# A change to a kernel

A Trainium2 kernel in raw Bass. Each change is traced through the code before it is run; then its result is given, and at the end why.

## The inputs

From the reference program:

~~~python
D_MODEL = 1024
BATCH = 1
SEQ = 512
DEPTH = 1
DEC_BATCH = 8
DEC_SEQ = 1
PAST_LEN = 2048
PAGE_SIZE = 128
H_A = 4
DK_A = 128
DV_A = 128
W_QK_A = H_A * DK_A
W_V_A = H_A * DV_A
C_CONV = 2 * W_QK_A + W_V_A
CONV_W = 4
CHUNK = 64
H_B = 8
HD_B = 64
W_B = H_B * HD_B
MOBA_BLOCK = 256
MOBA_TOPK = 3
Q_BLOCK = 64
ROPE_THETA = 500000.0
ROT_DIM = HD_B // 4
D_FF = 4 * D_MODEL
EPS = 1e-6
SPLIT_SIZES = (C_CONV, W_V_A, H_A, H_A, W_B, W_B, W_B, D_MODEL, D_MODEL)
N_IN = C_CONV + W_V_A + 2 * H_A + 3 * W_B + 2 * D_MODEL
F32 = jnp.float32
kernel_name = 'hybrid_gated_delta_moba_step'
_drawn_inputs = setup_inputs
def setup_inputs(seed: int = 0) -> dict:
    key = jax.random.key(seed)
    keys = jax.random.split(key, 20)
    n_pages = PAST_LEN // PAGE_SIZE
    n_pool = (DEC_BATCH * n_pages * 5) // 4
    def normal(k, shape, scale):
        return jax.random.normal(k, shape, F32) * scale
    def gain(k, shape):
        return 1.0 + normal(k, shape, 0.02)
    perm = jax.random.permutation(keys[4], n_pool)
    page_table = perm[:DEC_BATCH * n_pages].reshape(DEC_BATCH, n_pages).astype(jnp.int32)
    dt = jnp.exp(jax.random.uniform(keys[9], (DEPTH, H_A), F32, math.log(1e-3), math.log(1e-1)))
    return {
        'x_prompt': normal(keys[0], (BATCH, SEQ, D_MODEL), 1.0),
        'x_sample': normal(keys[1], (DEC_BATCH, DEC_SEQ, D_MODEL), 1.0),
        'cache_k': normal(keys[2], (DEPTH, n_pool, PAGE_SIZE, H_B, HD_B), 1.0),
        'cache_v': normal(keys[3], (DEPTH, n_pool, PAGE_SIZE, H_B, HD_B), 1.0),
        'page_table': page_table,
        'state_delta': normal(keys[5], (DEPTH, DEC_BATCH, H_A, DK_A, DV_A), 0.05),
        'state_conv': normal(keys[6], (DEPTH, DEC_BATCH, CONV_W - 1, C_CONV), 1.0),
        'norm1_w': gain(keys[7], (DEPTH, D_MODEL)),
        'w_in': normal(keys[8], (DEPTH, D_MODEL, N_IN), D_MODEL ** -0.5),
        'conv_w': normal(keys[10], (DEPTH, CONV_W, C_CONV), CONV_W ** -0.5),
        'a_log': jnp.log(jax.random.uniform(keys[11], (DEPTH, H_A), F32, 1.0, 16.0)),
        'dt_bias': dt + jnp.log(-jnp.expm1(-dt)),
        'delta_norm_w': gain(keys[12], (DEPTH, DV_A)),
        'w_proj_a': normal(keys[13], (DEPTH, W_V_A, D_MODEL), W_V_A ** -0.5),
        'w_proj_b': normal(keys[14], (DEPTH, W_B, D_MODEL), W_B ** -0.5),
        'w_out': normal(keys[15], (DEPTH, D_MODEL, D_MODEL), D_MODEL ** -0.5),
        'norm2_w': gain(keys[16], (DEPTH, D_MODEL)),
        'w_up': normal(keys[17], (DEPTH, D_MODEL, D_FF), D_MODEL ** -0.5),
        'w_down': normal(keys[18], (DEPTH, D_FF, D_MODEL), D_FF ** -0.5),
        'norm_f_w': gain(keys[19], (D_MODEL,)),
    }
def setup_inputs(seed=0):
    import zlib
    import numpy as np
    out = dict(_drawn_inputs(seed))
    spreads = {}
    factors = {'delta_norm_w': 65.478,
     'norm2_w': 9.353,
     'norm_f_w': 23.397,
     'cache_k': 4.447,
     'cache_v': 4.073}
    for name, (base, spread) in spreads.items():
        noise = np.random.default_rng([zlib.crc32(name.encode()), seed]).standard_normal(out[name].shape)
        drawn = base * np.exp(spread * noise) if base else spread * noise
        out[name] = jnp.asarray(drawn.astype(out[name].dtype))
    for name, factor in factors.items():
        out[name] = (out[name] * factor).astype(out[name].dtype)
    return out
~~~

## The kernel

This version passes the check below. Parts that the changes do not touch are left out, as marked.

~~~python
from contextlib import ExitStack
import numpy as np
import concourse.bass as bass
from concourse import mybir
ALU = mybir.AluOpType
ACT = mybir.ActivationFunctionType
AX = mybir.AxisListType
F32 = mybir.dt.float32
F32R = mybir.dt.float32r
I32 = mybir.dt.int32
U8 = mybir.dt.uint8
P = 128
# ... lines 13 to 15 left out
NT = SEQ + NS
KT = DM // P
# ... lines 18 to 43 left out
U_GATE = N1
U_MERGE = U_GATE + 16
U_OUT = U_MERGE + 8
U_MLP = U_OUT + 8
NU = U_MLP + 64
K_ID, K_ONE, K_TRI, K_PAST, K_LT8, K_ROPE = 0, 128, 256, 384, 896, 960
K_PAGE = K_ROPE + 5 * ROT
K_PICK = K_PAGE + HB
K_N = K_PICK + 4
LEVELS = 7
TILES = (4, 0, 1, 2, 3)
SPLIT_ORDER = (0, 2, 1, 3, 4, 6, 5, 7)
STAGES = (["sums", "decays", "turn", "products", "start"]
          + [f"{part}{lv}" for lv in range(1, LEVELS) for part in ("left", "right")]
          + ["inverse_k", "new_v", "new_state", "normalise", "turn_out", "keep_out"])
LAG = 4
def delta_order():
    slots = [[(stage, c) for c in range(p, NCH, 2) for stage in STAGES] for p in range(2)]
    n = len(slots[0])
    order = []
    for i in range(n + LAG):
        if i < n:
            order.append(slots[0][i])
        if i >= LAG:
            order.append(slots[1][i - LAG])
    return order
GROUPS = NS * NPAGE // 2
ROUNDS = GROUPS // 2
U_C, U_Z, U_TURN = 13, 25, 7
S_ROWS = 98
NC12, NWOVEN = U_Z - U_C, N1 - U_C
def keys_in_unit(u):
    return 2 if 7 <= u < 12 else 0
# ... lines 77 to 89 stand in the diff
                     ("sm_oms", 13), ("sel_turn", 15), ("sel_red", 16), ("sel2_turn", 17), ("select", 18), ("bias", 20),
# ... lines 91 to 97 stand in the diff
        fill[6 + half].append(("sm_rows", half))
# ... lines 99 to 106 stand in the diff
            if r == 15:
                fill[at + 2].append(("turn_values", 0))
    return fill
R_N1, R_N2, R_CW, R_DN, R_NF, R_N = 0, 8, 16, 64, 65, 73
def constants():
    i = np.arange(P)
    c = np.zeros((P, K_N), np.float32)
    c[:, K_ID:K_ID + P] = np.eye(P)
    c[:, K_ONE:K_ONE + P] = 1.0
    c[:, K_TRI:K_TRI + P] = i[:, None] <= i[None, :]
    c[:, K_PAST + SEQ - P:K_PAST + SEQ] = np.where(i[None, :] <= i[:, None], 0.0, -BIG)
    n = np.arange(8)
    c[:, K_LT8:K_LT8 + 64] = (n[None, :] < n[:, None]).reshape(1, 64)
    inv = np.exp(np.arange(HALF, dtype=np.float32) * np.float32(-2.0 * np.log(500000.0) / ROT))
    pos = np.full((5, P), PAST, np.float32)
    pos[:4] = np.arange(SEQ).reshape(4, P)
    ang = pos.T[:, :, None] * inv
    c[:, K_ROPE:K_PAGE] = np.concatenate([np.cos(ang), np.sin(ang)], -1).reshape(P, 5 * ROT)
    c[:, K_PAGE:K_PICK] = (i // 4 % HB)[:, None] == np.arange(HB)[None, :]
    c[:, K_PICK:] = ((i % 4) ^ (i // 32))[:, None] == np.arange(4)[None, :]
    m = np.zeros((P, LEVELS - 1, P), np.float32)
    for lv in range(LEVELS - 1):
        s = 1 << lv
        low = ((i[:, None] // s) % 2 == 1) & (i[None, :] // s == i[:, None] // s - 1)
        m[:, lv] = low.T if lv else low
    return c, m.reshape(P, (LEVELS - 1) * P)
class Link:
    def __init__(self, eng, sem):
# ... lines 135 to 139 left out
def hybrid_step(nc, const_f, const_m, x_prompt, x_sample, cache_k, cache_v, page_table, state_delta, state_conv,
# ... lines 141 to 148 left out
    with ExitStack() as ctx:
        pos = [16512]
        def at(name, shape, dt=F32, offset=None):
            size = int(np.prod(shape[1:])) * (1 if dt == U8 else 4)
            if offset is None:
                offset = pos[0]
                pos[0] += (size + 31) // 32 * 32
            return nc.alloc_sbuf_tensor_at(name, shape, dt, offset=offset)
# ... lines 157 to 166 left out
        gate_a = at("gate_a", [P, 8, NT], F32, ht_at)
# ... lines 168 to 235 left out
        r1 = pos[0]
        ring = at("ring", [P, 4, 2, WB], F32, r1)
        lg = at("lg", [P, NS, HB, NPAGE], F32, r1 + 16384)
        mtv = at("mtv", [P, 4, WB], F32, r1 + 20480)
        cmf = at("cmf", [P, LEVELS - 1, P], F32, r1 + 20480)
        sq_ = [at("sqb0", [P, HA, DA], F32, r1 + 20480), at("sqb1", [P, HA, DA], F32, r1 + 26624)]
        st = at("st", [P, 2, HA, DA], F32, r1 + 22528)
        tm = at("tm", [P, NCH, CC], F32, r1 + 28672)
        xin = at("xin", [P, 5, DM], F32, r1 + 28672)
        wr = at("wr", [R_N, P], F32, r1 + 28672 + 20480)
        yn = at("yn", [P, 5, DM], F32, r1 + 28672 + 20480 + 512)
        state = at("state", [P, NS * HA, DA], F32, r2)
        dbc = at("dbc", [P, DA, NS * HA], F32, r2 + 16640)
        zs = at("zs", [P, 4, NT], F32, r1 + 53248)
        mts = at("mts", [NS, 3 * WB], F32, r1 + 53248)
        mq = at("mq", [P, 2, NT], F32, r1 + 77952)
        scr = at("scr", [3 * NS, CC], F32, r1 + 70144)
        rtmp = at("rtmp", [P, 2, SEQ], F32, r1 + 28672)
        otmp = at("otmp", [NS, WB], F32, r1 + 32768)
        qt = at("qt", [P, 4, SEQ], F32, r1 + 61568)
        kt = at("kt", [P, 4, SEQ], F32, r1 + 69760)
        d0 = r1 + 61568
        qgt = at("qgt", [P, 2, HA, P], F32, d0)
        Dm = at("Dm", [P, 2, HA, P], F32, d0 + 4096)
        Em = at("Em", [P, 2, HA, P], F32, d0 + 8192)
        An = at("An", [P, 2, HA, P], F32, d0 + 12288)
        qkt = at("qkt", [P, 2, HA, P], F32, d0 + 16384)
        sts = at("sts", [P, 4, HA, DA], F32, ht_at + 4 * NT * 4)
        sts6 = at("sts6", [P, HA, DA], F32, rb_at)
        sts7 = at("sts7", [P, HA, DA], F32, ht_at + 3 * NT * 4)
        sqc = at("sqc", [P, 2 * HA, DA], F32, d0 + 16384)
        gate_b = at("gate_b", [P, 8, NT], F32, d0)
        mh = at("mh", [P, KT, NT], F32R, r1)
        ml = at("ml", [P, KT, NT], F32R, r1 + 16640)
        sga = at("sga", [P, NT], F32, r1 + 53248)
        sgb = at("sgb", [P, NT], F32, r1 + 55328)
        mx_ = at("mx_", [P, NT], F32, r1 + 57408)
        sqh = at("sqh", [P, 2, NT], F32, r1 + 33280)
        ssum = at("ssum", [P, NT], F32, r1 + 37440)
        rel = at("rel", [P, 2, NT], F32, r1 + 39520)
        uu = at("uu", [P, 2, NT], F32, r1 + 43680)
        ys = at("ys", [NS, DM], F32, r1 + 61568)
        assert r1 + 82208 <= 229376, r1 + 82208
        ps = ctx.enter_context(nc.psum_tensor("ps", [P, 8 * 512], F32))
        def bank(b, n=512, rows=P):
            return ps[0:rows, b * 512:b * 512 + n]
        def unit_ps(b):
            return ps[:, b * 1024 + 256:b * 1024 + 256 + NT]
        ident, ones = cf[:, K_ID:K_ID + P], cf[:, K_ONE:K_ONE + P]
        def sem(name):
            return ctx.enter_context(nc.semaphore(name))
        def bc(ap, shape):
            return ap.broadcast_to(shape)
        (c_landed, x_landed0, x_landed1, x_landed2, x_landed3, x_landed4, pt_landed, st_landed, stored, stored_kv,
         stored_cs, ht_kept, ht_landed, id_landed, wr_landed, qb_kept, qb_landed, qb_rest) = [sem(n) for n in (
            "c_landed", "x_landed0", "x_landed1", "x_landed2", "x_landed3", "x_landed4", "pt_landed", "st_landed",
            "stored", "stored_kv", "stored_cs", "ht_kept", "ht_landed", "id_landed", "wr_landed", "qb_kept", "qb_landed", "qb_rest")]
        x_landed = [x_landed0, x_landed1, x_landed2, x_landed3, x_landed4]
        w_landed = [sem(f"w_landed{i}") for i in range(4)]
        kv_landed = [sem(f"kv_landed{i}") for i in range(4)]
        a_own, v_own, g_own = sem("a_own"), sem("v_own"), sem("g_own")
        w_split_hi, w_split_lo, unit_done = sem("w_split_hi"), sem("w_split_lo"), sem("unit_done")
        unit_out = sem("unit_out")
        names = """x_squares eps_set x_roots y_ready y_turned ht_turned ht_out xn_ready xh_out xl_out mq_turned mt_out mts_out vn_out rope_k
# ... lines 300 to 304 left out
            on_ready on_turned on_gated ona_h_out ona_l_out bd_out sd_out gate_out mix_ready
            mh_out ml_out h_out sq2_out ssum_ready hx_h hx_l rel_out relsq_out uu_ready uh_out ul_out yt_turned
            hw_out h_half sq_half sum_half yf_sums yf_root yf_inv ys_done y_act y_dve v_scaled vb_masked vb_turned att_norm att_turned""".split()
        S = {n: sem(n) for n in names}
# ... lines 309 to 318 left out
        once_at = {name: (engine, i) for engine, steps in once.items() for i, name in enumerate(steps)}
# ... lines 320 to 328 left out
        def w_source(u):
# ... lines 330 to 334 left out
            if u < U_MERGE:
                branch, j = divmod(u - U_GATE, 8)
# ... lines 337 to 343 left out
        def load_unit(eng, u):
            if u >= 4:
                eng.wait_ge(S_lo, u - 3)
            for half, src in enumerate(w_source(u)):
# ... lines 348 to 354 left out
            act.activation(w_high[:, u % 2], w_raw[:, s], ACT.Copy).then_inc(S_hi, 1)
        def split_low(dve, u, base=0):
            dve.wait_ge(S_hi, base + (u + 1))
            dve.tensor_tensor(w_low[:, u % 2], w_raw[:, u % 4], w_high[:, u % 2].bitcast(F32),
                              ALU.subtract).then_inc(S_lo, 1)
        def product(pe, u, out, rhs_h, rhs_l, ks=range(KT), before_k=None, first=0, whole=None):
            n, last = whole or len(ks), None
            for i, k in enumerate(ks):
                if before_k is not None:
                    before_k(i)
                for w, x in ((w_high, rhs_h), (w_high, rhs_l), (w_low, rhs_h)):
                    for a, b in ((0, 256), (256, NT)):
                        last = pe.matmul(out[:, a:b], w[:, u % 2, k, :], x[:, i, a:b],
                                         start=(first + i == 0 and w is w_high and x is rhs_h),
                                         stop=(first + i == n - 1 and w is w_low), skip_group_check=True)
            return last
        def out_ps(j):
            return unit_ps((U_OUT + j) % 2 + (2 if j < 2 else 0))
        def score_bank(n, cols=512):
            return bank(4 + n % 2, cols)
        turn_bank, rows_bank = bank(6), bank(7)
        def woven_ps(m):
            return unit_ps((U_C + m) % 2)
        def turned_half(k, half):
            first = 2048 * (1 - half) + 256 * k
            return ps[:, first:first + 256]
        def token_half(ap, half):
            return ap[:, 256 * half:256 * half + 256]
# ... lines 383 to 389 stand in the diff
            return b + 1 + b // 4
        block = ctx.enter_context(nc.Block())
        @block.sync
        def _(sp):
            sp.dma_start(cf[:, 0:P], const_f[:, 0:P]).then_inc(id_landed, 16)
            sp.dma_start(xin[0:NS, 4, :], xs).then_inc(x_landed[4], 16)
            for t in range(4):
                sp.dma_start(xin[:, t, :], xp[t * P:(t + 1) * P, :]).then_inc(x_landed[t], 16)
            load_unit(sp, 0)
            load_unit(sp, 1)
            sp.dma_start(cf[:, P:], const_f[:, P:]).then_inc(c_landed, 16)
            sp.dma_start(cmf[:], const_m.rearrange("p (l c) -> p l c", l=LEVELS - 1)).then_inc(c_landed, 16)
            sp.dma_start(alog[:], bc(a_log, [P, HA])).then_inc(c_landed, 16)
            sp.dma_start(dtb[:], bc(dt_bias, [P, HA])).then_inc(c_landed, 16)
            sp.dma_start(scr[:], state_conv[0].rearrange("b i c -> (b i) c")).then_inc(c_landed, 16)
            load_unit(sp, 2)
            load_unit(sp, 3)
            sp.dma_start(pt[:], page_table.rearrange("b n -> (b n)").rearrange("(o n) -> o n", o=1)).then_inc(pt_landed, 16)
            sp.dma_start(sc_sample[0, :, 0:2, :], state_conv[0, :, 1:3, :]).then_inc(stored, 16)
            sp.wait_ge(pt_landed, 16)
            npool = cache_k.shape[1]
            def keep_queries():
                sp.wait_ge(*done("rope_q"))
                sp.dma_start(qb_dram, mts[:, 0:WB]).then_inc(qb_kept, 16)
                sp.wait_ge(qb_kept, 16)
                for first, last, landed in ((0, 1, qb_landed), (1, NS, qb_rest)):
                    sp.dma_start(qb[:, first:last].rearrange("p b c -> p (b c)"),
                                 bc(qb_dram[first:last].rearrange("(o b) c -> o (b c)", o=1), [P, (last - first) * WB]))\
# ... lines 418 to 443 left out
            for n in range(NA):
                if n and n % 2 == 0 and U_C + 5 + n // 2 < U_GATE + 4:
# ... lines 446 to 509 left out
            for i, (t, half) in enumerate(((3, 0), (3, 512), (1, 0), (1, 512))):
# ... lines 511 to 520 left out
        def _(g):
# ... lines 522 to 593 left out
            behind[KEYS_BEFORE] = U_GATE + 2
# ... lines 595 to 656 left out
        def _(act):
# ... lines 658 to 666 left out
            for i, t in enumerate(TILES):
                n = P if t < 4 else NS
                act.wait_ge(x_landed[t], 16)
                A(junk[0:n, :], xin[0:n, t, :], ACT.Square, scale=DM ** -0.5, accum_out=ss[0:n, t:t + 1])\
# ... lines 671 to 677 left out
            for half in range(2):
                act.wait_ge(S["y_turned"], 3 + 2 * half)
                for i, k in enumerate(SPLIT_ORDER):
                    act.wait_ge(S["xl_out"], KT * half + max(i, 1))
                    A(token_half(xh[:, k], half), turned_half(k, half), ACT.Copy,
                      scale=fw[:, R_N1 + k:R_N1 + k + 1]).then_inc(S["xh_out"], 1)
# ... lines 684 to 702 left out
            m_of = {u: (j if kind == "q" else 4 + j if kind == "k" else 8 + j)
                    for u, (kind, j, _) in enumerate(UNITS1) if kind in "qkv"}
            def head_out(n):
                act.wait_ge(S["qk_turned"], n + 1)
                A((qt if n < 4 else kt)[:, n % 4], bank(7), ACT.Copy, scale=ATT_SCALE if n < 4 else 1.0)\
                    .then_inc(S["qk_out"], 1)
            for u, (kind, j, _) in enumerate(UNITS1[:U_C]):
# ... lines 710 to 729 left out
                else:
                    A(baf[:], unit_ps(u % 2)[0:8, :], ACT.Copy).then_inc(unit_out, 1)
# ... lines 732 to 734 left out
                if u == 7:
                    act.wait_ge(*done("ba_out"))
                    A(beta[:], ba[:, :, 0:HA], ACT.Tanh, scale=0.5).then_inc(*did("sig_out"))
                    link(A(alog[:], alog[:], ACT.Exp))
                    act.wait_ge(*done("sp_in"))
                    link(A(gt[:], gt[:], ACT.Exp, scale=-1.0))
# ... lines 741 to 747 left out
            def conv_taps(m):
# ... lines 749 to 751 left out
                A(cvr[:, m % 2], woven_ps(m)[:, 0:SEQ], ACT.Copy, scale=fw[:, R_CW + 36 + m:R_CW + 37 + m])\
                    .then_inc(S["tap_out"], 1)
                A(tail[:, m], woven_ps(m)[:, SEQ - 3:NT], ACT.Copy).then_inc(unit_out, 1)
            def conv_tanh(m):
                act.wait_ge(S["conv_out"], m + 1)
                act.wait_ge(unit_out, U_C + m + 1)
                A(woven_ps(m)[:, 0:SEQ], cvr[:, m % 2], ACT.Tanh).then_inc(S["th_out"], 1)
            def z_tanh(m):
                act.wait_ge(unit_done, U_C + m + 1)
                A(zs[:, m - NC12], woven_ps(m), ACT.Tanh, scale=0.5).then_inc(unit_out, 1)
# ... lines 762 to 767 left out
            def exp_scores(n):
# ... lines 769 to 774 left out
                A(prob[:, n % 2, 0:N], score_bank(n, N), ACT.Exp, scale=-1.0, bias=nbias[:, n % 3:n % 3 + 1],
# ... lines 776 to 785 left out
            for n in range(NA):
# ... lines 787 to 810 left out
                if n == 26:
                    act.wait_ge(S["bd_out"], 1)
                    A(xp4[:, :, :, 0], cvs[:], ACT.Tanh).then_inc(*did("sm_tanh"))
# ... lines 814 to 822 left out
                    A(sqc[:].rearrange("p a d -> p (a d)"), tm[:, c, 0:2 * HA * DA], ACT.Square).then_inc(S["sq_out"], 1)
                if n == 3:
                    act.wait_ge(S["mt_out"], 12)
                    act.wait_ge(S["mts_out"], 12)
                    act.dma_start(v_prompt[0, 0].rearrange("(t p) h d -> p t (h d)", p=P), mtv[:])\
                        .then_inc(stored_kv, 16)
                    act.dma_start(v_sample[0].rearrange("b s h d -> (b s) (h d)"), mts[:, 2 * WB:])\
                        .then_inc(stored_kv, 16)
                if h == TURN_AT and q_t >= 1:
                    attention_high(q_t - 1)
            act.wait_ge(*done("sm_sums"))
            A(bank(4, 64), bank(4, 64), ACT.Sqrt, bias=eps[:])
            act.wait_ge(S["sq_red"], NCH)
            A(qks[:], qks[:], ACT.Sqrt, bias=eps[:]).then_inc(*did("ssr_out"))
            A(ss[:, 0:1], eps[:], ACT.Tanh)
            act.wait_ge(S["k_scaled"], 1)
            for i, scaled in ((0, "q_scaled"), (1, "k_scaled")):
                for h in range(HA):
                    part = tm[:, 1, i * 512 + h * DA:i * 512 + (h + 1) * DA]
                    last = A(part, part, ACT.Copy, scale=qks[:, 1, HA * i + h:HA * i + h + 1])
                last.then_inc(S[scaled], 1)
            act.wait_ge(S["pt_turned"], NA)
            act.wait_ge(S["att_pv"], NA)
            act.wait_ge(S["tm_turned"], NC12)
            def gate(n):
                u = U_GATE + n
                if n < 12:
                    load_unit(act, u + 4)
                act.wait_ge(unit_done, u + 1)
                if n == 3:
                    act.wait_ge(*done("sm_kv1"))
                A((gate_a if n < 8 else gate_b)[:, n % 8], gate_ps(n), ACT.Tanh, scale=0.5).then_inc(S["gate_out"], 1)
                split_high(act, u + 2)
            gate(0)
            attention_high(3)
            def by_head(ap):
                return ap.rearrange("p (h c) -> p h c", h=HA)
            def decays(c):
                p, X = c % 2, by_head(slot_banks(c % 2)[0])
                act.wait_ge(S["gb_sums"], c + 1)
                if c >= 2:
                    act.wait_ge(S["ona_l_out"], c - 1)
                A(glx[:, c, 0:HA], X[:, :, P - 1], ACT.Exp).then_inc(S["dec_in"], 1)
                for h in range(HA):
                    last = A(An[:, p, h], X[:, h], ACT.Abs, scale=-1.0, bias=gc[:, c, h:h + 1])
                last.then_inc(S["dec_in"], 1)
                act.wait_ge(S["dec_in"], 2 * c + 2)
                A(An[:, p], An[:, p], ACT.Exp, scale=-1.0).then_inc(S["dec_n"], 1)
                act.wait_ge(S["dec_n"], c + 1)
                A(glx[:, c, HA:], An[:, p, :, P - 1], ACT.Copy).then_inc(S["gl_out"], 1)
                if c < 2:
                    act.wait_ge(S["q_scaled"], c + 1)
                    for h in range(HA):
                        last = A(sq_[p][:, h], tm[:, c, h * DA:(h + 1) * DA], ACT.Copy, scale=egc[:, c, h:h + 1])
                    last.then_inc(S["qg_scaled"], 1)
            filled = delta_fill()
            for i, (stage, c) in enumerate(delta_order()):
                p, rep = c % 2, c // 2
                lv = int(stage[-1]) if stage[-1].isdigit() else 0
                n_lv = (LEVELS - 1) * rep + lv
                X, Y = (by_head(b) for b in slot_banks(p))
                if stage == "decays":
                    if c != 2:
# ... lines 886 to 925 left out
                elif stage == "keep_out":
# ... lines 927 to 930 left out
                    if c == 0:
                        A(ss[:, 0:1], eps[:], ACT.Tanh)
                for what, k in filled[i]:
                    if what == "gate" and k % 4 == 3:
                        gate(k // 4)
                    elif what == "sm_rows":
                        act.wait_ge(*done(f"sm_kv{k}"))
                        act.wait_ge(S["k_prod"], 40)
                        A(srow[:, k], bank(6 + k, 512, S_ROWS), ACT.Copy).then_inc(*did(f"sm_rows{k}"))
                    elif what == "sm_osq":
                        act.wait_ge(*done("sm_dlt"))
                        A(sn[:], so[:], ACT.Square).then_inc(*did("sm_osq"))
                    elif what == "sm_oroot":
                        act.wait_ge(*done("sm_oms"))
                        A(sn[:], sn[:], ACT.Sqrt).then_inc(*did("sm_oroot"))
                    elif what == "sm_oh":
                        act.wait_ge(*done("sm_on"))
                        A(ona_h[:, :, SEQ:NT], sn[:].rearrange("p (h b) -> p h b", h=HA), ACT.Copy).then_inc(*did("sm_oh"))
                    elif what == "lg_exp":
                        act.wait_ge(*done("lg_biased"))
                        A(lg[:], lg[:], ACT.Exp, scale=ATT_SCALE).then_inc(*did("lg_exp"))
                        A(own[:], own[:], ACT.Exp, scale=ATT_SCALE).then_inc(*did("own_exp"))
                    elif what == "tail_out":
                        act.wait_ge(*done(f"tail_turned{k}"))
                        act.wait_ge(S["k_prod"], 24)
                        A(cst[:, 512 * k:512 * k + 512], bank(6, 512, 3 + NS), ACT.Copy).then_inc(*did(f"tail_out{k}"))
                        if k == 2:
                            act.wait_ge(*done("tail_out2"))
                            act.dma_start(sc_prompt[0, 0], cst[0:3, :]).then_inc(stored_cs, 16)
                            act.dma_start(sc_sample[0, :, 2, :], cst[3:3 + NS, :]).then_inc(stored_cs, 16)
# ... lines 961 to 967 stand in the diff
            gate(15)
            for j in range(8):
                split_high(act, U_MERGE + j + 2)
                act.wait_ge(S["mix_ready"], j + 1)
                A(mh[:, j], mx_[:], ACT.Copy, scale=0.5).then_inc(S["mh_out"], 1)
            for j in range(8):
                split_high(act, U_OUT + j + 2)
                act.wait_ge(S["h_out"], j + 1)
                if j >= 2:
                    act.wait_ge(S["ssum_ready"], j - 1)
                A(sqh[:, j % 2], ht[:, j], ACT.Square).then_inc(S["sq2_out"], 1)
                A(xh[:, j], ht[:, j], ACT.Copy, scale=fw[:, R_N2 + j:R_N2 + j + 1]).then_inc(S["hx_h"], 1)
            def mlp(g, last=False):
                for i in range(16):
                    if 1 <= i <= 8:
                        act.wait_ge(S["uu_ready"], g * 8 + i)
                        A(mh[:, i - 1], uu[:, (i - 1) % 2], ACT.Copy).then_inc(S["uh_out"], 1)
                    if not (last and i >= 14):
                        split_high(act, U_MLP + i + 2, g * 16)
                    if i < 8:
                        act.wait_ge(unit_done, g * 16 + (U_MLP + i + 1))
                        A(rel[:, i % 2], unit_ps((U_MLP + i) % 2), ACT.Relu).then_inc(S["rel_out"], 1)
                        act.wait_ge(S["rel_out"], g * 8 + (i + 1))
                        A(rel[:, i % 2], rel[:, i % 2], ACT.Square).then_inc(S["relsq_out"], 1)
                    if last and i >= 8:
                        j = i - 8
                        if j >= 2:
                            act.wait_ge(S["ssum_ready"], 8 + j - 1)
# ... lines 996 to 1003 left out
                        A(hw[:, j], ht[:, j], ACT.Copy, scale=fw[:, R_NF + j:R_NF + j + 1]).then_inc(S["hw_out"], 1)
# ... lines 1005 to 1011 left out
            A(rstd[:, 0:4], ps[:, 1024:1028], ACT.Sqrt, bias=eps[:], scale=1.0 / DM).then_inc(S["yf_root"], 1)
            A(rstd[0:NS, 4:5], ps[0:NS, 1028:1029], ACT.Sqrt, bias=eps[0:NS], scale=1.0 / DM).then_inc(S["yf_root"], 1)
            act.wait_ge(S["yf_inv"], 1)
            for i, (t, turned, first) in enumerate(((0, 2, 0), (2, 4, 1024))):
                act.wait_ge(S["yt_turned"], turned)
                A(yy[:, t], ps[:, first:first + DM], ACT.Copy, scale=rstd[:, t:t + 1]).then_inc(S["y_act"], 1)
# ... lines 1018 to 1020 left out
        def _(v):
            link = Link(v, v_own)
            TT, TS, STT = v.tensor_tensor, v.tensor_scalar, v.scalar_tensor_tensor
            link(v.memset(ba[:], 0.0))
            v.memset(eps[:], EPS).then_inc(S["eps_set"], 1)
            for i, t in enumerate(TILES):
# ... lines 1027 to 1044 left out
            split_low(v, 0)
            for half in range(2):
                for i, k in enumerate(SPLIT_ORDER):
                    v.wait_ge(S["xh_out"], KT * half + i + 2)
                    STT(token_half(xl[:, k], half), turned_half(k, half), fw[:, R_N1 + k:R_N1 + k + 1],
                        token_half(xh[:, k], half).bitcast(F32), ALU.mult, ALU.subtract).then_inc(S["xl_out"], 1)
            split_low(v, 1)
# ... lines 1052 to 1089 left out
            def conv(m):
# ... lines 1091 to 1094 left out
                for back in (1, 2, 3):
                    ins = STT(c[:, back:SEQ], x[:, 0:SEQ - back], w[3 - back], c[:, back:SEQ], ALU.mult, ALU.add)
# ... lines 1097 to 1100 left out
            def conv_silu(m):
                v.wait_ge(S["th_out"], m + 1)
                v.wait_ge(S["conv_out"], m + 1)
                STT(cvr[:, m % 2], woven_ps(m)[:, 0:SEQ], 1.0, cvr[:, m % 2], ALU.add, ALU.mult)\
                    .then_inc(S["silu_out"], 1)
            def z_silu(m):
                v.wait_ge(unit_out, U_C + m + 1)
                STT(zs[:, m - NC12], zs[:, m - NC12], 1.0, woven_ps(m), ALU.add, ALU.mult)\
                    .then_inc(*did(f"z_out{m - NC12}"))
            n_red = 0
            for u, (kind, j, _) in enumerate(UNITS1[:U_C]):
                if u != 4:
                    split_low(v, u + 2)
                if u == 4:
                    v.wait_ge(S["mts_out"], 4)
                    sample_rotate().then_inc(*did("rope_q"))
                    split_low(v, u + 2)
# ... lines 1118 to 1168 left out
            for n in range(NA):
# ... lines 1170 to 1175 left out
                if n % 2 == 0 and n:
# ... lines 1177 to 1180 left out
                    split_low(v, U_C + m + 2)
# ... lines 1182 to 1207 left out
            split_low(v, U_GATE + 1)
# ... lines 1209 to 1241 left out
            def new_gated():
# ... lines 1243 to 1245 left out
                STT(sn[:].rearrange("p (h b) -> p h b", h=HA), so[:].rearrange("p (b h) -> p h b", h=HA),
# ... lines 1247 to 1312 left out
            def keep_values(b):
# ... lines 1314 to 1319 left out
                else:
                    v.wait_ge(S["vb_masked"], masked(b - 1))
                    STT(vb[:], bank(6), pick, vb[:], ALU.mult, ALU.add).then_inc(S["vb_masked"], 1)
# ... lines 1323 to 1331 left out
            for i, (stage, c) in enumerate(delta_order()):
# ... lines 1333 to 1340 left out
                elif stage == "products":
# ... lines 1342 to 1344 left out
                    for h in range(HA):
                        ins = STT(An[:, p, h], Y[:, h], nbeta[:, c, h:h + 1], An[:, p, h],
# ... lines 1347 to 1364 left out
                elif stage == "new_state":
# ... lines 1366 to 1368 left out
                    else:
# ... lines 1370 to 1372 left out
                        for h in range(HA):
                            ins = STT(st[:, (c + 1) % 2, h], st[:, c % 2, h], glx[:, c, h:h + 1],
# ... lines 1375 to 1383 left out
                elif stage == "keep_out":
                    v.wait_ge(S["on_turned"], c + 1)
                    for h in range(HA):
                        ins = STT(An[:, p, h], Y[:, h], fw[:, R_DN:R_DN + 1],
# ... lines 1388 to 1392 left out
                for what, n in filled[i]:
                    if what == "key":
                        reduce_keys(KEYS_BEFORE + n, 1)
                    elif what == "low":
                        split_low(v, U_GATE + n)
                    elif what == "sm_prep":
                        new_rows()
                    elif what == "sm_bc":
                        new_factors()
                    elif what == "sm_delta":
                        new_outputs()
                    elif what == "sm_oms":
                        new_means()
                    elif what == "sm_on":
                        new_gated()
                    elif what == "sm_onl":
                        new_low()
                    elif what == "sel_red":
                        reduce_pages()
                    elif what == "select":
                        select_blocks()
                    elif what == "lg_bias":
                        bias_scores()
                    elif what == "row_sums":
                        sum_rows()
                    elif what == "den_out":
                        denominators()
                    elif what == "mask":
# ... lines 1421 to 1430 stand in the diff
            link(v.tensor_copy(o_s[:].rearrange("p c (q b) -> p q c b", q=2), bank(7, 4 * NS).rearrange("p (q c b) -> p q c b", q=2, c=4)))
            v.wait_ge(S["vn_out"], 4)
            for hh in range(2):
                sl = slice(64 * hh, 64 * hh + 64)
                w_own = s3[sl, :].rearrange("p (b c e) -> p c b e", b=NS, e=2)[:, :, :, hh]
                w_den = s4[sl, :].rearrange("p (b c e) -> p c b e", b=NS, e=2)[:, :, :, hh]
                o4 = s5[sl, :].rearrange("p (c b) -> p c b", c=4)
                link(TT(o4, w_own, vnew_s[sl], ALU.mult))
                link(TT(o4, o4, o_s[sl], ALU.add))
                link(TT(s6[sl, :].rearrange("p (c b) -> p c b", c=4), o4, w_den, ALU.mult))
            v.wait_ge(v_own, link.n)
            v.tensor_copy(s4[:, 0:32], s6[:]).then_inc(*did("os_ready"))
            v.wait_ge(*done("os_h"))
            TT(onb_l[:, :, SEQ:NT], s4[:, 0:32].rearrange("p (c b) -> p c b", c=4), onb_h[:, :, SEQ:NT].bitcast(F32),
               ALU.subtract).then_inc(*did("os_l"))
            split_low(v, U_MERGE + 1)
            v.wait_ge(stored, 32)
            for j in range(8):
                u = U_MERGE + j
                v.wait_ge(unit_done, u + 1)
                v.wait_ge(S["gate_out"], 16)
                b = 2 * (1 - j % 2)
                link(STT(sga[:], gate_a[:, j], 1.0, unit_ps(b), ALU.add, ALU.mult))
                link(STT(sgb[:], gate_b[:, j], 1.0, unit_ps(b + 1), ALU.add, ALU.mult))
                if j >= 1:
                    v.wait_ge(S["mh_out"], j)
                TT(mx_[:], sga[:], sgb[:], ALU.add).then_inc(S["mix_ready"], 1)
                if j < 7:
                    split_low(v, u + 2)
                v.wait_ge(S["mix_ready"], j + 1)
                v.wait_ge(S["mh_out"], j + 1)
                STT(ml[:, j], mx_[:], 0.5, mh[:, j].bitcast(F32), ALU.mult, ALU.subtract).then_inc(S["ml_out"], 1)
                v.wait_ge(S["ml_out"], j + 1)
            split_low(v, U_OUT + 1)
            for j in range(8):
                v.wait_ge(unit_done, U_OUT + j + 1)
                v.wait_ge(ht_landed, 16 * (j + 1))
                TT(ht[:, j], out_ps(j), ht[:, j], ALU.add).then_inc(S["h_out"], 1)
                split_low(v, U_OUT + j + 2)
                v.wait_ge(S["sq2_out"], j + 1)
                if j == 0:
                    v.tensor_copy(ssum[:], sqh[:, 0]).then_inc(S["ssum_ready"], 1)
                else:
                    v.wait_ge(S["ssum_ready"], j)
                    TT(ssum[:], ssum[:], sqh[:, j % 2], ALU.add).then_inc(S["ssum_ready"], 1)
                v.wait_ge(S["hx_h"], j + 1)
                STT(xl[:, j], ht[:, j], fw[:, R_N2 + j:R_N2 + j + 1], xh[:, j].bitcast(F32), ALU.mult, ALU.subtract)\
                    .then_inc(S["hx_l"], 1)
            v.wait_ge(*done("ss_sums"))
            link(TS(rb[:], unit_ps(2), 1.0 / DM, EPS, ALU.mult, ALU.add))
            v.reciprocal(rb[:], rb[:]).then_inc(*did("inv_ready"))
            v.wait_ge(*done("inv_ready"))
            def mlp(g, last=False):
                for i in range(16):
                    if 1 <= i <= 8:
# ... lines 1486 to 1488 left out
                    if i >= 8:
                        j = i - 8
                        v.wait_ge(unit_done, g * 16 + (U_MLP + i + 1))
                        if last and j == 7:
                            TT(ht[:, 7, 0:256], unit_ps((U_MLP + i) % 2)[:, 0:256], ht[:, 7, 0:256], ALU.add)\
                                .then_inc(S["h_half"], 1)
                            TT(ht[:, 7, 256:NT], unit_ps((U_MLP + i) % 2)[:, 256:NT], ht[:, 7, 256:NT], ALU.add)\
                                .then_inc(S["h_out"], 1)
                        else:
                            TT(ht[:, j], unit_ps((U_MLP + i) % 2), ht[:, j], ALU.add).then_inc(S["h_out"], 1)
                    if not (last and i >= 14):
                        split_low(v, U_MLP + i + 2, g * 16)
# ... lines 1501 to 1535 left out
        def _(pe):
            mm, tr = pe.matmul, pe.transpose
            def turn4(dst_bank, srcs, n=P):
                for i, s in enumerate(srcs):
# ... lines 1540 to 1542 left out
            for i, t in enumerate(TILES):
# ... lines 1544 to 1565 left out
            def first_unit():
                pe.wait_ge(S["xl_out"], 1 + KT)
                for half, (a, b) in enumerate(((0, 256), (256, NT))):
                    for i, k in enumerate(SPLIT_ORDER):
# ... lines 1570 to 1611 left out
            for u, (kind, j, _) in enumerate(UNITS1[:U_C]):
# ... lines 1613 to 1626 left out
                else:
                    product(pe, u, unit_ps(u % 2), xh, xl, before_k=between).then_inc(unit_done, 1)
# ... lines 1629 to 1653 left out
            def gate(n, first=0, last=KT):
                u = U_GATE + n
                if first == 0:
                    pe.wait_ge(S_lo, u + 1)
                    if n < 2:
                        pe.wait_ge(*done(f"z_out{2 + n}"))
                    else:
                        pe.wait_ge(S["gate_out"], n if n < GATES_DELTA else n - 1)
                end = product(pe, u, gate_ps(n), xh[:, first:last], xl[:, first:last], range(first, last),
                              whole=KT, first=first)
                if last == KT:
                    end.then_inc(unit_done, 1)
# ... lines 1666 to 1732 left out
            gate(0, 0, 2)
            pv_prompt(NA - 1)
            gate(0, 2, 8)
            gate(1, 0, 2)
# ... lines 1737 to 1806 left out
            def value_round(n):
                b, part = divmod(n, 4)
                if n == 0:
                    pe.wait_ge(*done("lg_exp"))
                elif part == 0:
                    pe.wait_ge(S["vb_masked"], masked(b - 1))
                for g in (2 * n, 2 * n + 1):
                    pe.wait_ge(kv_landed[g % 4], 32 * (2 * NS + g // 4 + 1))
                    for i in range(2):
                        strip = 2 * (g % 2) + i
                        last = mm(bank(6)[32 * strip:32 * strip + 32, :],
                                  lg[:, b].rearrange("p h (s r) -> p r (h s)", r=4)[:, part],
                                  ring[:, g % 4, i, :], start=(part == 0), stop=(part == 3), skip_group_check=True)
                    last.then_inc(S["pv_done"], 1)
            def heads(out, pairs):
                for h in range(HA):
                    for i, (left, right) in enumerate(pairs):
# ... lines 1824 to 1835 left out
            def turn_heads(out, srcs):
                for h, src in enumerate(srcs):
# ... lines 1838 to 1840 left out
            for i, (stage, c) in enumerate(delta_order()):
# ... lines 1842 to 1847 left out
                if stage == "sums":
                    if c >= 2:
                        pe.wait_ge(S["s_out"], c - 1)
                    elif c == 0:
                        pe.wait_ge(S["gate_out"], 1)
# ... lines 1853 to 1919 left out
                    heads(Y, from_state + [(lambda h: qkt[:, p, h], lambda h: An[:, p, h])])\
                        .then_inc(S["o_sums"], 1)
                elif stage == "turn_out":
                    pe.wait_ge(S["on_ready"], c + 1)
                    turn_heads(Y, [sq_[p][:, h] for h in range(HA)]).then_inc(S["on_turned"], 1)
                for what, k in filled[i]:
                    if what == "gate":
                        gate(k // 4, 2 * (k % 4), 2 * (k % 4) + 2)
                    elif what == "sm_bcast":
                        spread_factors()
                    elif what == "sm_kv":
                        state_products(k)
                    elif what == "sm_turn":
                        turn_state_rows()
                    elif what == "sm_osum":
                        sum_outputs()
                    elif what == "sel_turn":
                        turn_scores()
                    elif what == "sel2_turn":
                        turn_pages()
                    elif what == "bias":
                        spread_bias()
                    elif what == "den":
                        sum_weights()
                    elif what == "tail":
                        turn_tail(k)
                    elif what == "round":
                        value_round(k)
# ... lines 1948 to 1964 stand in the diff
            gate(15, 4, 8)
            pe.wait_ge(*done("os_l"))
            for j in range(8):
                u, b = U_MERGE + j, 2 * (1 - j % 2)
                pe.wait_ge(S_lo, u + 1)
                if j == 1:
                    pe.wait_ge(S["gate_out"], 16)
                elif j >= 2:
                    pe.wait_ge(S["mix_ready"], j - 1)
                product(pe, u, unit_ps(b), ona_h, ona_l, range(4))
                product(pe, u, unit_ps(b + 1), onb_h, onb_l, range(4, 8)).then_inc(unit_done, 1)
            for j in range(8):
                u = U_OUT + j
                pe.wait_ge(S_lo, u + 1)
                if j >= 4:
                    pe.wait_ge(S["h_out"], j - 1)
                else:
                    pe.wait_ge(S["mix_ready"], 7 if j < 2 else 8)
                product(pe, u, out_ps(j), mh, ml,
                        before_k=(lambda k: pe.wait_ge(S["ml_out"], k + 1)) if j == 0 else None).then_inc(unit_done, 1)
            def mlp(g):
                for i in range(16):
                    u = U_MLP + i
                    pe.wait_ge(S_lo, g * 16 + (u + 1))
                    if i < 2 or i >= 10:
                        pe.wait_ge(S["h_out"], g * 8 + (7 + i if i < 2 else 8 + i - 9))
                    else:
                        pe.wait_ge(S["rel_out"], g * 8 + (i - 1))
# ... lines 1993 to 1996 left out
                    product(pe, u, unit_ps(u % 2), rh, rl, before_k=wait_u).then_inc(unit_done, 1)
                    if i == 0 and isinstance(g, int):
                        pe.wait_ge(S["ssum_ready"], 8)
                        for a, b in ((0, 256), (256, NT)):
                            last = mm(unit_ps(2)[:, a:b], ones, ssum[:, a:b], start=True, stop=True)
# ... lines 2002 to 2037 left out
def kernel(**inputs):
# ... lines 2039 to 2048 left out
    for i, shape in enumerate(_OUTS):
# ... lines 2050 to 2053 left out
~~~

## The check

Each version is built for the chip and then run in the instruction-level simulator with its race detector on. The run must end, and the outputs must be finite and agree with the reference within bounds. A version can fail by a data race, a semaphore race, a deadlock, NaN or inf, wrong values, a read of memory that it has not written, or a refusal by the build. The simulator fills memory that was never written with NaN and refuses most reads of bytes that still belong to an earlier tile.

## Change 1, to the kernel above

~~~diff
--- before.py
+++ after.py
@@ -77,13 +77,13 @@
 def keys_in_step(n):
     return 2 if n % 8 == 5 or n >= 24 and n % 2 else 1
 KEYS_BEFORE = sum(keys_in_unit(u) for u in range(U_C)) + sum(keys_in_step(n) for n in range(NA))
-ROUNDS_DELTA = 26
-GATES_DELTA = 9
+ROUND_ITEMS = (24, 27, 29, 31, 33, 38, 40, 42, 45, 48, 50, 54, 56, 58, 62, 66, 69, 72, 75, 78, 80, 81, 84, 87)
+GATES_DELTA = 10
 def delta_fill():
     fill = [[] for _ in range(len(delta_order()))]
     for i in range(GROUPS - KEYS_BEFORE):
         fill[i - (i >= 9)].append(("key", i))
-    quarters = [0, 1, 1, 2, 2, 3, 3, 6, 8, 9, 10, 11, 13, 14, 16, 17, 18, 19, 20, 21, 36, 42, 43, 45, 46, 47, 48, 82, 83, 88, 89]
+    quarters = [0, 1, 1, 2, 2, 3, 3, 6, 8, 9, 10, 11, 13, 14, 16, 17, 18, 19, 20, 21, 28, 30, 32, 39, 41, 47, 50, 55, 58, 62, 68, 72, 75, 81, 84]
     for i, at in enumerate(quarters):
         fill[at].append(("gate", 5 + i))
     for name, at in (("sm_prep", 2), ("sm_bcast", 4), ("sm_bc", 4), ("sm_turn", 8), ("sm_delta", 9), ("sm_osq", 10), ("sm_osum", 12),
@@ -91,7 +91,7 @@
                      ("lg_bias", 21), ("lg_exp", 21), ("row_sums", 22), ("den", 25), ("den_out", 26), ("sm_oroot", 36), ("sm_on", 39),
                      ("sm_oh", 40), ("sm_onl", 41)):
         fill[at].append((name, 0))
-    for u, at in ((3, 3), (4, 6), (5, 14), (6, 19), (7, 30), (8, 47), (9, 60)):
+    for u, at in ((3, 3), (4, 6), (5, 14), (6, 19), (7, 29), (8, 43), (9, 57), (10, 74)):
         fill[at].insert(0, ("low", u))
     for half in range(2):
         fill[5 + half].append(("sm_kv", half))
@@ -99,8 +99,7 @@
     for k in range(3):
         fill[11 + k].append(("tail", k))
         fill[12 + k].append(("tail_out", k))
-    for r in range(ROUNDS_DELTA):
-        at = 24 + 13 * r // 5 + (r == 24)
+    for r, at in enumerate(ROUND_ITEMS):
         fill[at].append(("round", r))
         if r % 4 == 3:
             fill[at + 1].append(("mask", r // 4))
@@ -383,7 +382,7 @@
         def mix_ps(u):
             return unit_ps(u % 2 if u else 3)
         def gate_ps(n):
-            return unit_ps(0 if 0 < n < GATES_DELTA else 1 if n == 0 else n % 2)
+            return unit_ps(0 if 0 < n < GATES_DELTA else 1 if n == 0 else (n + 1) % 2)
         def slot_banks(p):
             return bank(2 + 2 * p), bank(3 + 2 * p)
         def masked(b):
@@ -961,7 +960,7 @@
             act.wait_ge(S["s_out"], NCH)
             act.dma_start(sd_prompt[0, 0].rearrange("h d e -> d h e"), st[:, NCH % 2]).then_inc(stored, 16)
             act.wait_ge(S["ona_l_out"], NCH)
-            for n in range(9, 15):
+            for n in range(10, 15):
                 gate(n)
             act.wait_ge(*done("os_ready"))
             A(onb_h[:, :, SEQ:NT], s4[:, 0:32].rearrange("p (c b) -> p c b", c=4), ACT.Copy).then_inc(*did("os_h"))
@@ -1421,10 +1420,10 @@
                         keep_values(n)
                 if i == 0:
                     split_low(v, U_GATE + 2)
-            split_low(v, U_GATE + 10)
             split_low(v, U_GATE + 11)
+            split_low(v, U_GATE + 12)
             keep_values(6)
-            for u in range(U_GATE + 12, U_GATE + 17):
+            for u in range(U_GATE + 13, U_GATE + 17):
                 split_low(v, u)
             keep_values(7)
             v.wait_ge(S["vb_turned"], 2)
@@ -1948,17 +1947,23 @@
                     elif what == "turn_values":
                         turn_values(k)
             pe.wait_ge(S["on_gated"], NCH - 1)
-            gate(9)
+            value_round(24)
+            gate(10, 0, 6)
+            value_round(25)
+            gate(10, 6, 8)
+            gate(11, 0, 4)
             value_round(26)
-            gate(10)
+            gate(11, 4, 8)
+            gate(12, 0, 2)
             value_round(27)
-            gate(11)
+            gate(12, 2, 8)
             value_round(28)
-            gate(12)
+            gate(13, 0, 4)
             value_round(29)
-            gate(13)
+            gate(13, 4, 8)
+            gate(14, 0, 2)
             value_round(30)
-            gate(14)
+            gate(14, 2, 8)
             value_round(31)
             gate(15, 0, 4)
             turn_values(1)
~~~

### Trace

1. Hunks, in order.
 - `ROUND_ITEMS` replaces `ROUNDS_DELTA`: 24 value rounds (0 to 23) inside the delta order instead of 26. `GATES_DELTA` goes from 9 to 10. The quarters list grows from 31 to 35 and is moved (weights, `unit_ps(0)`, `gate_a`/`gate_b`).
 - "low" items move, and `(10, 74)` is added (`w_low`, `S_lo`).
 - Rounds, masks and `turn_values` take their places from `ROUND_ITEMS` (`ring`, bank 6, `vb`).
 - `gate_ps` parity becomes `(n + 1) % 2` for n >= 10.
 - The ACT tail loop starts at gate 10.
 - The Vector tail does lows 11, 12, `keep_values(6)`, 13 to 16, `keep_values(7)`.
 - The PE tail interleaves rounds 24 to 31 with partial gates 10 to 14.

2. Positions. There are 5 + 12 + 6 = 23 stages and, with four chunks, 46 entries per slot and 92 items. Slot 0 entry k >= 4 stands at 2k-4; slot 1 entry k stands at 2k+5 up to k=41, then entries 42 to 45 stand at 88 to 91. Chunk 0 `new_state` is item 34. Chunk 2: `sums` 42, `turn` 46, `products` 48, `inverse_k` 76, `new_v` 78, `new_state` 80, `normalise` 82, `turn_out` 84, `keep_out` 86. Chunk 3: `turn` 55, `inverse_k` 85, `new_v` 87, `new_state` 88, `keep_out` 91. The largest new item is mask 5 at 88, so no index leaves the list.

3. Gate quarters. `("gate", 5 + i)` with 35 entries gives k = 5 to 39. Gate 1 ends at item 1, gate 2 at 3, gate 3 at 10, gate 4 at 16, gate 5 at 20. Gate 6 stands at 21, 28, 30, 32; gate 7 at 39, 41, 47, 50; gate 8 at 55, 58, 62, 68; gate 9 at 72, 75, 81, 84. The old list ended gate 8 at 82, 83, 88, 89 and left gate 9 to the tail.

4. Can a low wait for a high that comes later? `split_low(U_GATE + u)` needs `split_high` from ACT `gate(u-2)`. Low 7 at 29 follows gate 5 (20); low 8 at 43 follows gate 6 (32); low 9 at 57 follows gate 7 (50); low 10 at 74 follows gate 8 (68). PE needs low 7 by 39, low 8 by 55, low 9 by 72. Closed. `load_unit(act, u + 4)` needs `S_lo` of unit u, which is earlier too.

5. PSUM. Gates 1 to 9 all use `unit_ps(0)` (columns 256 to 775, banks 0 and 1) and wait `S["gate_out"] >= n`, so the previous gate is evacuated. Gate 10 uses `unit_ps(1)`, banks 2 and 3, the banks of slot 0. `pe.wait_ge(S["on_gated"], NCH - 1)` puts it behind chunk 2's `keep_out`. Gate 11 uses unit 0 and waits `gate_out >= 10`, so gate 9 is out. Gate 12 uses unit 1 and waits 11; gate 15 uses unit 0 and waits 14, so gate 13 is out. Bank 6 is disjoint from all of these. Splitting a gate keeps the start flag at `first + i == 0`. Closed.

6. Rounds and masks. Round 3 at 31, mask 0 at 32, round 4 at 33; round 15 at 66, mask 3 at 67, `turn_values` 0 at 68, round 16 at 69; round 23 at 87, mask 5 at 88. Round 24 is b=6, part 0, and waits `masked(5)` = 7, provided by mask 5. The order of masks and turns is kept. The `ring` loading is left out, so its pacing is not judged.

7. Tail deadlock? Vector low 11 needs ACT gate 9 (item 84). Low 12 needs ACT gate 10, and PE reaches the end of gate 10 with low 10 alone. `keep_values(6)` needs round 27; before it PE runs `gate(12, 0, 2)`, which needs low 12, issued before `keep_values(6)`, and `gate_out >= 11`. Round 28 needs mask 6. Gate 13 needs low 13, which follows mask 6 and needs ACT gate 11. Gate 14's start needs low 14 and ACT gate 12, both reachable. `split_low(U_GATE + 16)` needs gate 14, finished after round 30. `keep_values(7)` follows, then `turn_values(1)`. No cycle.

8. Where does ACT now write the tanh? `A((gate_a if n < 8 else gate_b)[:, n % 8], gate_ps(n), ...)`. Gate 8 writes `gate_b[:, 0]`. `gate_b = at("gate_b", [P, 8, NT], F32, d0)`, so a row is 520 * 4 = 2080 bytes: gate 8 covers d0 to d0+2080, gate 9 covers d0+2080 to d0+4160. `qgt = at("qgt", [P, 2, HA, P], F32, d0)` is 4096 bytes: slot 0 is d0 to d0+2048, slot 1 is d0+2048 to d0+4096. Gate 8 therefore covers all of `qgt[:, 0]` and 32 bytes of slot 1; gate 9 covers the rest of slot 1 and 64 bytes of `Dm`.

9. Is `qgt` still live at item 68? Its name and the scaling `sq_[p]` by `egc` with `qg_scaled` make it the turned, decayed query. The read is on PE in `heads(Y, from_state + [(lambda h: qkt[:, p, h], lambda h: An[:, p, h])])`, feeding `o_sums`; the definition of `from_state` is left out, but a state term of the output takes the decayed query against the state. This product is printed just before the `turn_out` branch, and its partner operand `An` appears to carry the new values by then, so it comes after `new_v`. For chunk 2 that is item 80 or so; for chunk 3 about 88.

10. Old schedule against this: gate 8's last quarter was item 89, so its `unit_done` came behind PE's item 88 and the tanh followed the last `qgt` read. In the new schedule `unit_done` for gate 8 comes at PE item 68, and ACT writes `gate_b[:, 0]` in its item 68, between chunk 2's `turn` (46) and its output product (80). Nothing printed makes `gate` wait for `o_sums`.

11. Race or ordered overwrite? PE's gate 9 at item 72 does `pe.wait_ge(S["gate_out"], 9)`, satisfied only after gate 8's tanh has incremented. The PE read at 80 follows that wait on the same queue, so it is ordered after the ACT write: no data race, but stale queries replaced by tanh values in [-1, 1]. All are written bytes, so no NaN.

12. Gate 9's write at ACT item 84 also precedes PE's read for chunk 3 at 88. An unordered pair would be a race there. ACT takes part in chunk 2's `keep_out` (item 86) after its gate 9, Vector's `ona_l` there plausibly waits for it, and ACT's `new_v` work at item 87 precedes PE's item 88. Those waits are left out, so a race stays possible, though ordering is likelier.

13. Forecast. PSUM, split weights and the tail close. The fault is the early evacuation of gates 8 and 9 into `gate_b`, which shares bytes with live `qgt`. Chunk 2's overwrite is ordered by `gate_out`, so the delta-branch outputs for tokens 256 onward come out finite and wrong. A race on gate 9 against chunk 3 ranks second, resting on unprinted waits.

Verdict before the run: it gives wrong values (chance of passing: 10 in 100).

### Result

The version read memory that it had not written, or went out of bounds.

~~~text
RuntimeError: Attempt to read data for sbuf tensor qgt_144 (id: 101) accessed memory that's potentially conflicting with
  - gate_b_153 (line 155, 
~~~

## Trying a fix

Steps 8 to 11 found this: the bytes of `qgt_144` (id 101) belong to `gate_b_153` when they are read. Gates 8 and 9 need 4160 bytes off `d0`; `tm[:, 0]`, likely idle after chunk 0's item 40, offers 6144 and keeps the new schedule.

~~~diff
--- before.py
+++ after.py
@@ -265,4 +265,5 @@
         sqc = at("sqc", [P, 2 * HA, DA], F32, d0 + 16384)
         gate_b = at("gate_b", [P, 8, NT], F32, d0)
+        gate_c = at("gate_c", [P, 2, NT], F32, r1 + 28672)
         mh = at("mh", [P, KT, NT], F32R, r1)
         ml = at("ml", [P, KT, NT], F32R, r1 + 16640)
@@ -851,5 +852,6 @@
                 if n == 3:
                     act.wait_ge(*done("sm_kv1"))
-                A((gate_a if n < 8 else gate_b)[:, n % 8], gate_ps(n), ACT.Tanh, scale=0.5).then_inc(S["gate_out"], 1)
+                A((gate_a if n < 8 else gate_c if n < GATES_DELTA else gate_b)[:, n % 8], gate_ps(n), ACT.Tanh, scale=0.5)\
+                    .then_inc(S["gate_out"], 1)
                 split_high(act, u + 2)
             gate(0)
@@ -1451,5 +1453,5 @@
                 b = 2 * (1 - j % 2)
                 link(STT(sga[:], gate_a[:, j], 1.0, unit_ps(b), ALU.add, ALU.mult))
-                link(STT(sgb[:], gate_b[:, j], 1.0, unit_ps(b + 1), ALU.add, ALU.mult))
+                link(STT(sgb[:], (gate_c if j < 2 else gate_b)[:, j], 1.0, unit_ps(b + 1), ALU.add, ALU.mult))
                 if j >= 1:
                     v.wait_ge(S["mh_out"], j)
~~~

Gates 8 and 9 no longer touch `qgt` or `Dm`, and gate 10 onward follows the last `ona_l_out`. `ml[:, 5]` to `ml[:, 7]` reuse the new bytes only after merge steps 0 and 1 have read them. The space total is unchanged. Risks are a left-out late use of `tm[:, 0]`, a missing wait on its readers, and a second fault in the earlier gate 6 or the `ring` loading. Chance of passing: 77 in 100.

The patched version passed the check.

The patch cures the fault: gates 8 and 9 get bytes apart from `qgt` and `Dm`, with no added wait and nothing of the change given up. The pass shows neither a conflict over `tm[:, 0]` nor a second fault in gate 6 or the loading; it was not run on a chip. That `tm[:, 0]` is idle after item 40 was a guess at left-out lines. `GATES_DELTA` now also selects the tensor, in the tanh only; the merge's `j < 2` would have to follow it.

## Why change 1 failed

The rule that decides the case is the check's own: it refuses most reads of bytes that still belong to an earlier tile. Before the change, gate 8's `unit_done` came behind PE's item 88, and gate 9 ran after the delta order, so the shared bytes were free.

A chip would be harmed if the refused read is the state product, whose lines are left out: gate 9's wait for `gate_out` 9 places the overwrite before PE's later reads, so tanh values would serve as queries (not run).

The trace in hindsight. Steps 8 to 10 hold. Step 11 went wrong in turning the overlap into an outcome: "All are written bytes, so no NaN". It assumed that a read of overwritten but initialised bytes would run on to finite wrong values. The check also refuses most such reads when the bytes belong to another tensor, and `qgt` and `gate_b` are two separately allocated tensors at `d0`. The ordering that step 11 used to exclude a race, PE's wait for `gate_out` 9, therefore pointed to the refusal, not to a comparison of outputs. Step 13 and the verdict repeat step 11's wrong outcome.

Step 12 discussed only gate 9 for chunk 3. By step 8's own arithmetic, gate 8 already overwrites 32 bytes of slot 1. The second fault it kept open, gate 9 against chunk 3, is absent from the patched version, since gate 9 no longer writes in `qgt`. Step 5 is wrong on one wait: gate 1 waits for `z_out3` (`if n < 2`), not for `gate_out`; this is harmless there, because gate 0 uses `unit_ps(1)`.

To carry over. When a schedule change moves a write earlier into an allocation that shares an offset with another tensor, list the last read and the last write of every overlapping name. If a read under the old name follows the moved write in order, and its bytes were not written again under the old name in between, it is a read of the kind that this simulator mostly refuses, before any output is compared.
